# A change to a kernel

A Trainium2 kernel in Tile. Each change is traced through the code before it is run; then its result is given, and at the end why.

## The inputs

From the reference program:

~~~python
D_MODEL = 1024
BATCH = 1
SEQ = 256
DEPTH = 2
GRID_W = 64
CTX_LEN = 256
HEAD_DIM = 64
N_BRANCH = 4
BRANCH_W = 256
MLA_HEADS = 4
MLA_NOPE = 64
MLA_ROPE = 32
MLA_V = 64
MLA_Q_RANK = 256
MLA_KV_RANK = 256
ML_HEADS = 4
ML_HEAD_DIM = 64
ML_CHUNK = 128
WG_HEADS = 4
WG_KV_HEADS = 2
WINDOW = 128
Q_BLOCK = 128
FN_GROUPS = 4
FN_GROUP_W = 64
D_FF = 2816
ROPE_BASE = 10000.0
EPS = 1e-6
IN_SPLITS = (MLA_Q_RANK, MLA_KV_RANK, MLA_ROPE,
             ML_HEADS * ML_HEAD_DIM, ML_HEADS * ML_HEAD_DIM, ML_HEADS * ML_HEAD_DIM, ML_HEADS * ML_HEAD_DIM, 4 * ML_HEADS,
             WG_HEADS * HEAD_DIM, WG_KV_HEADS * HEAD_DIM, WG_KV_HEADS * HEAD_DIM,
             FN_GROUPS * FN_GROUP_W)
D_IN = sum(IN_SPLITS)
kernel_name = "hybrid_dit_mla_mlstm_swa_fnet"
_drawn_inputs = setup_inputs
def setup_inputs(seed: int = 0) -> dict:
    key = jax.random.key(seed)
    ks = jax.random.split(key, 32)
    f32 = jnp.float32
    L, D = DEPTH, D_MODEL
    def nrm(k, shape, scale=1.0):
        return jax.random.normal(k, shape, f32) * scale
    def gain(k, shape):
        return 1.0 + nrm(k, shape, 0.05)
    f_bias = jnp.linspace(3.0, 6.0, ML_HEADS, dtype=f32)
    b_ml_gates = jnp.concatenate([
        nrm(ks[14], (L, ML_HEADS), 0.1),
        f_bias + nrm(ks[15], (L, ML_HEADS), 0.1),
        nrm(ks[16], (L, ML_HEADS), 0.1),
        f_bias + nrm(ks[17], (L, ML_HEADS), 0.1)], axis=-1)
    return {
        "x": nrm(ks[0], (BATCH, SEQ, D)),
        "c": nrm(ks[1], (BATCH, D)),
        "ctx": nrm(ks[2], (BATCH, CTX_LEN, D)),
        "c_ctx": nrm(ks[3], (D,)),
        "w_mod": nrm(ks[4], (L, D, 6 * D), 0.5 * D ** -0.5),
        "b_mod": nrm(ks[5], (L, 6 * D), 0.02),
        "g_pre_mix": gain(ks[6], (L, D)),
        "g_post_mix": gain(ks[7], (L, D)),
        "g_pre_ffn": gain(ks[8], (L, D)),
        "g_post_ffn": gain(ks[9], (L, D)),
        "w_in": nrm(ks[10], (L, D, D_IN), D ** -0.5),
        "g_qa": gain(ks[11], (L, MLA_Q_RANK)),
        "w_uq": nrm(ks[12], (L, MLA_Q_RANK, MLA_HEADS * (MLA_NOPE + MLA_ROPE)), MLA_Q_RANK ** -0.5),
        "g_kva": gain(ks[13], (L, MLA_KV_RANK)),
        "w_ukv": nrm(ks[18], (L, MLA_KV_RANK, MLA_HEADS * (MLA_NOPE + MLA_V)), MLA_KV_RANK ** -0.5),
        "w_ml_conv": nrm(ks[19], (L, 3, 2 * ML_HEADS * ML_HEAD_DIM), 3 ** -0.5),
        "b_ml_gates": b_ml_gates,
        "wg_sink": nrm(ks[20], (L, WG_HEADS), 0.5),
        "w_gate": nrm(ks[21], (L, N_BRANCH, D, D), D ** -0.5),
        "b_gate": nrm(ks[22], (L, N_BRANCH, D), 0.02),
        "w_branch": nrm(ks[23], (L, N_BRANCH, BRANCH_W, D), BRANCH_W ** -0.5),
        "w_out": nrm(ks[24], (L, D, D), D ** -0.5),
        "w_up": nrm(ks[25], (L, D, 2 * D_FF), D ** -0.5),
        "w_ffn_conv": nrm(ks[26], (L, 3, D_FF), 3 ** -0.5),
        "b_ffn_conv": nrm(ks[27], (L, D_FF), 0.02),
        "w_down": nrm(ks[28], (L, D_FF, D), D_FF ** -0.5),
    }
def setup_inputs(seed=0):
    import zlib
    import numpy as np
    out = dict(_drawn_inputs(seed))
    spreads = {}
    factors = {'g_post_ffn': 2.732,
     'g_qa': 8.0,
     'g_kva': 8.0,
     'wg_sink': 8.0,
     'b_gate': 8.0,
     'b_ffn_conv': 7.67}
    for name, (base, spread) in spreads.items():
        noise = np.random.default_rng([zlib.crc32(name.encode()), seed]).standard_normal(out[name].shape)
        drawn = base * np.exp(spread * noise) if base else spread * noise
        out[name] = jnp.asarray(drawn.astype(out[name].dtype))
    for name, factor in factors.items():
        out[name] = (out[name] * factor).astype(out[name].dtype)
    return out
~~~

## The kernel

This version passes the check below. Parts that the changes do not touch are left out, as marked.

~~~python
# ... lines 1 to 4 stand in the diff
from concourse import mybir
from concourse._compat import with_exitstack
F32 = mybir.dt.float32
F32R = mybir.dt.float32r
BF16 = mybir.dt.bfloat16
I32 = mybir.dt.int32
AF = mybir.ActivationFunctionType
ALU = mybir.AluOpType
AX = mybir.AxisListType
D = 1024
KT = D // 128
SEQ = 256
CTX = 256
T = CTX + SEQ
NT = T // 128
L = 2
D_FF = 2816
NF = D_FF // 128
GRID_W = 64
EPS = 1e-6
BIG = 1e30
MLA_SCALE = 96.0 ** -0.5
WG_SCALE = 0.125
V_BMOD, V_GPRE, V_GPOST, V_GPREF, V_GPOSTF = 0, 48, 56, 64, 72
V_GQA, V_GKVA, V_MLCONV, V_BGATE = 80, 82, 84, 96
V_FCONV, V_FB, V_MLB, V_SINK, V_N = 128, 194, 216, 232, 236
C_ID, C_ONE, C_DFT, C_CC, C_CS = 0, 128, 256, 768, 896
C_WCOS, C_WSIN, C_MCOS, C_MSIN = 1024, 1280, 1536, 1792
C_TU, C_TL, C_K = 2048, 2176, 2304
# ... lines 34 to 39 stand in the diff
def constants():
    c = np.zeros((128, C_N), np.float64)
    i = np.arange(128)
    c[:, C_ID:C_ID + 128] = np.eye(128)
    c[:, C_ONE:C_ONE + 128] = 1.0
    n = np.arange(256)
    ang = 2 * np.pi * ((n[:, None] * n[None, :]) % 256) / 256
    dft = np.concatenate([np.cos(ang)[:, 0:129], np.sin(ang)[:, 1:128]], 1) / 16
# ... lines 48 to 50 left out
    for g in range(2):
        s = slice(64 * g, 64 * g + 64)
# ... lines 53 to 63 left out
    wc, ws = tables(16)
    mc, msn = tables(8)
    for g in range(2):
        c[64 * g:64 * g + 64, C_WCOS:C_WCOS + 256] = wc
        c[64 * g:64 * g + 64, C_WSIN:C_WSIN + 256] = ws
# ... lines 69 to 82 left out
def pack(x, c, ctx, c_ctx, w_mod, b_mod, g_pre_mix, g_post_mix, g_pre_ffn, g_post_ffn,
         w_in, g_qa, w_uq, g_kva, w_ukv, w_ml_conv, b_ml_gates, wg_sink,
         w_gate, b_gate, w_branch, w_out, w_up, w_ffn_conv, b_ffn_conv, w_down):
    A = {}
    A["x"] = np.concatenate([ctx[0], x[0]], 0).T.reshape(KT, 128, T).transpose(1, 0, 2)
    A["c"] = np.stack([fm(c[0]), fm(c_ctx)], -1).reshape(128, 16)
    A["consts"] = constants()
    w = w_mod.reshape(L, KT, 128, 48, 4, 32)
    w = np.concatenate([w[:, :, :, a:b] for a, b in ((0, 4), (8, 12), (4, 8), (12, 48))], 3).reshape(L, KT, 128, 6, 8, 4, 32)
    A["wmod"] = w.transpose(0, 3, 1, 2, 5, 4, 6).reshape(L, 6, KT, 128, 1024)
    gates = np.concatenate([b_ml_gates[:, 0:4], b_ml_gates[:, 8:12], b_ml_gates[:, 4:8], b_ml_gates[:, 12:16]], 1)
    A["vecs"] = np.concatenate([
# ... lines 95 to 97 left out
        fm(w_ffn_conv).transpose(0, 2, 1, 3).reshape(L, 128, 3 * NF), fm(b_ffn_conv),
# ... lines 99 to 101 left out
    seg = [w_in[:, :, o[i]:o[i + 1]] for i in range(12)]
    wq = seg[8]
    fmc = np.concatenate([seg[0], seg[1], seg[3], seg[4], seg[6],
                          wq[:, :, 0:64], wq[:, :, 128:192], wq[:, :, 64:128], wq[:, :, 192:256], seg[9]], 2)
    A["win"] = tiles_fm(fmc)
    g = seg[7]
    g = np.concatenate([g[:, :, 0:4], g[:, :, 8:12], g[:, :, 4:8], g[:, :, 12:16]], 2)
    for n, t in (("wta", np.concatenate([seg[5], seg[10], g, seg[2]], 2)), ("wtb", seg[11])):
        A[n] = t.reshape(L, KT, 128, -1).transpose(0, 2, 1, 3).reshape(L, 128, -1)
# ... lines 111 to 113 left out
    for h in range(4):
        nope, rope = q[:, :, :, h, :64], q[:, :, :, h, 64:]
        heads.append(np.concatenate([nope, rope, zz] if h % 2 == 0 else [rope, zz, nope], 3))
# ... lines 117 to 123 left out
    up = tiles_fm(w_up).reshape(L, 2, NF, 128, 1024)
# ... lines 125 to 127 left out
class Net:
    def __init__(self, ctx, tc, A, dbg=None):
        self.tc, self.nc, self.A, self.dbg = tc, tc.nc, A, dbg
# ... lines 131 to 134 left out
        self.hp = pool("hp", bufs=16)
        self.tp = pool("tp", bufs=6)
        self.sp = pool("sp", bufs=3)
        self.dp = pool("dp", bufs=2, space=bass.MemoryType.DRAM)
        self.ps = pool("ps", bufs=4, space=bass.MemoryType.PSUM)
        self.n = 0
    def nm(self, s):
        self.n += 1
        return f"{s}_{self.n}"
    def u(self, shape, dt=F32):
        return self.up.tile([128] + list(shape), dt, tag="u", name=self.nm("u"))
    def t2(self, shape, dt=F32, tag="t2", bufs=None):
        tag = {"kwg": "kr", "P": "pp", "PT": "pp", "ytm": "pp", "dg": "pp", "yt": "pp", "cv": "pp"}.get(tag, tag)
        bufs = {"t2": 8, "rs": 2, "kr": 2, "pp": 5, "tg": 2}[tag]
        return self.tp.tile([128] + list(shape), dt, tag=tag, name=self.nm(tag), bufs=bufs)
    def sm(self, shape, tag, dt=F32, bufs=3):
        return self.sp.tile([128] + list(shape), dt, tag=tag, name=self.nm(tag), bufs=bufs)
    def pg(self, shape):
        return self.ps.tile([128] + list(shape), F32, tag="g", name=self.nm("pg"), bufs=3)
    def pa(self, shape):
        return self.ps.tile([128] + list(shape), F32, tag="a", name=self.nm("pa"), bufs=5)
    def pf(self, shape):
        self.turn = not getattr(self, "turn", False)
        return self.pa(shape) if self.turn else self.pg(shape)
    def weights(self, src, cols, ahead=False):
# ... lines 160 to 167 left out
        held = self.held > 0
# ... lines 169 to 177 left out
        for i, (ah, al, bh, bl) in enumerate(pairs):
# ... lines 179 to 183 left out
        for _ in self.mm3_steps(out, pairs):
            pass
    def gemm_steps(self, out, w, x, cols, k0=0, m=128, ms=128, off=0):
        wh, wl = w
        pairs = []
        for k, (xh, xl) in enumerate(x):
            s = slice(off + (k0 + k) * ms, off + (k0 + k) * ms + m)
            pairs.append((wh[:, s], wl[:, s], xh[:, cols], xl[:, cols]))
        return self.mm3_steps(out, pairs)
    def gemm(self, *args, **kw):
        for _ in self.gemm_steps(*args, **kw):
            pass
    def fill(self, us):
        self.owed = min(self.owed, 0) + us * 2400
        while self.owed > 0 and self.fillers:
            try:
                self.owed -= next(self.fillers[0])
            except StopIteration:
                self.fillers.pop(0)
    def finish(self, f):
        while f in self.fillers:
            self.fill(1)
        self.owed = 0
    def gemm_tm(self, outs, x, ws, n, kg):
        steps = []
        for tt, out in outs:
            cols = slice(tt * 128, tt * 128 + 128)
            pairs = []
            for k, (xh, xl) in enumerate(x):
                s = slice((k % kg) * n, (k % kg) * n + n)
                pairs.append((k // kg, s, xh[:, cols], xl[:, cols]))
            steps.append(self.mm3_steps(out, ((xh, xl, ws[i][0][:, s], ws[i][1][:, s]) for i, s, xh, xl in pairs), len(pairs)))
        return zip(*steps, strict=True)
    def split(self, hi, lo, src, scale=None):
        nc = self.nc
        if scale is None:
            nc.scalar.copy(hi, src)
            nc.vector.tensor_tensor(lo, src, hi.bitcast(F32), op=ALU.subtract)
        else:
            nc.scalar.activation(hi, src, AF.Copy, scale=scale)
            nc.vector.scalar_tensor_tensor(lo, src, scale, hi.bitcast(F32), op0=ALU.mult, op1=ALU.subtract)
    def stack_q(self, dst, src, cols):
        nc = self.nc
        for i in range(2):
            own, oth = slice(64 * i, 64 * i + 64), slice(64 - 64 * i, 128 - 64 * i)
            nc.scalar.copy(dst[own, i, cols], src[own, cols])
            nc.vector.tensor_tensor(dst[oth, i, cols], src[own, cols], dst.bitcast(F32)[own, i, cols], op=ALU.subtract)
    def stack_k(self, hi, lo, src, cols):
        nc = self.nc
        for i in range(2):
            own, oth = slice(64 * i, 64 * i + 64), slice(64 - 64 * i, 128 - 64 * i)
            nc.scalar.copy(hi[own, i, cols], src[own, cols])
            nc.scalar.copy(hi[oth, i, cols], src[own, cols])
            nc.vector.tensor_tensor(lo[own, cols], src[own, cols], hi.bitcast(F32)[own, i, cols], op=ALU.subtract)
    def rsqrt(self, v):
        nc = self.nc
        stt, tt, ts = nc.vector.scalar_tensor_tensor, nc.vector.tensor_tensor, nc.vector.tensor_scalar
        y, s, nh, a, e, t, z, b, r = (self.sm([16], f"n{i}", bufs=3 if i == 8 else 1)[:v.shape[0], :v.shape[-1]] for i in range(9))
        ts(y.bitcast(I32), v.bitcast(I32), -0.5, float(0x5f3759df), op0=ALU.mult, op1=ALU.add)
        tt(a, y, y, op=ALU.mult)
        ts(s, y, 0.375, None, op0=ALU.mult)
        tt(e, a, v, op=ALU.mult)
        ts(nh, v, -0.5, None, op0=ALU.mult)
        stt(t, e, -10.0 / 3.0, e, op0=ALU.add, op1=ALU.mult)
        stt(z, t, 5.0, s, op0=ALU.add, op1=ALU.mult)
        tt(a, z, z, op=ALU.mult)
        tt(b, a, nh, op=ALU.mult)
        stt(r, b, 1.5, z, op0=ALU.add, op1=ALU.mult)
        return r
    def spread(self, r):
        n = r.shape[-1]
        ps = self.pa([T])
# ... lines 256 to 258 left out
    def sums(self, out, parts, n):
        prev = None
        for j in range(n):
            for i, p in enumerate(parts):
                ins = self.nc.tensor.matmul(out[:, j:j + 1], p[:, j * 128:j * 128 + 128], self.one[:, 0:1], start=i == 0, stop=i == len(parts) - 1)
                if i == 0:
                    self.chain(ins, prev)
            prev = (ins.ins if hasattr(ins, "ins") else ins).name
    def squares(self, tiles, cols):
# ... lines 268 to 270 left out
        for i in range(0, len(tiles), 2):
            a, b = self.t2([w]), self.t2([w])
            nc.scalar.activation(a, tiles[i][:, cols], AF.Square)
            nc.scalar.activation(b, tiles[i + 1][:, cols], AF.Square)
            nc.vector.tensor_tensor(a, a, b, op=ALU.add)
            part.append(a)
        return part
    def rstd(self, tiles, cols, room):
        n = (cols.stop - cols.start) // 128
        part = self.squares(tiles, cols)
        room(0)
        ps = self.pa([NT])
        self.sums(ps, part, n)
        room(1)
        v = self.sm([16], "nv", bufs=1)[:, :n]
        self.nc.vector.tensor_scalar(v, ps[:, :n], 1.0 / (128 * len(tiles)), EPS, op0=ALU.mult, op1=ALU.add)
        return self.spread(self.rsqrt(v))
    def new_pair(self):
# ... lines 289 to 301 stand in the diff
                nc.vector.tensor_scalar(t[:, cs], t[:, cs], a, s, op0=ALU.mult, op1=ALU.add)
# ... lines 303 to 363 stand in the diff
            nc.vector.tensor_tensor(q[0:32], q[0:32], r[0:32], op=ALU.mult)
            nc.vector.scalar_tensor_tensor(v2, q[0:32], 1.0 / D, v2, op0=ALU.mult, op1=ALU.add)
# ... lines 366 to 389 stand in the diff
            (queue or nc.gpsimd).dma_start(out=t, in_=self.xd[:, m:m + n, c0:])
            self.xt.append(t)
            self.x += [t[:, i] for i in range(n)]
    def spill(self, m, c0, c1):
        n = 2 * T // (T - c0)
        if m % n == n - 1:
            self.nc.gpsimd.dma_start(out=self.xd[:, m - n + 1:m + 1, c1:], in_=self.xt[m // n][:, :, c1 - c0:])
    def start(self):
        nc, A = self.nc, self.A
# ... lines 399 to 401 left out
        self.xms = self.cp.tile([128, T // 32], F32, tag="xms", name="xms")
        self.cs = self.cp.tile([128, KT, 32], F32, tag="cs", name="cs")
# ... lines 404 to 406 left out
        self.xd = A["x"]
        self.load_x(0, nc.sync)
        nc.vector.memset(self.cs, 0.0)
        nc.scalar.activation(self.cs[:, :, 0:2], cin.rearrange("p (k t) -> p k t", t=2), AF.Silu)
        self.one = self.k[:, C_ONE:C_ONE + 128]
        self.ident = self.k[:, C_ID:C_ID + 128]
    def start2(self):
        nc, A = self.nc, self.A
        nc.sync.dma_start(out=self.k[:, 256:], in_=A["consts"][:, 256:C_K])
        wm = self.t2([T])
# ... lines 417 to 427 left out
    def kc(self, o, n, p=slice(0, 128)):
        return self.k[p, o:o + n]
    def mod_rounds(self, l, rounds, queue):
        nc = self.nc
        if rounds[0] == 0:
            self.mods[l] = self.cp.tile([128, 48, 2], F32, tag=f"mod{l}", name=f"mod{l}")
        mods = self.mods[l]
        todo = [(r, k) for r in rounds for k in range(KT)]
        loaded = []
        def load():
            if todo:
                r, k = todo.pop(0)
                st = self.u([4, 256])
                queue.dma_start(out=st, in_=self.A["wmod"][l, r, k].rearrange("p (g n) -> p g n", g=4))
                loaded.append((r, k, st))
        def steps():
            b = self.vec[l][:, V_BMOD:V_BMOD + 48].unsqueeze(2).to_broadcast([128, 48, 2])
            while loaded or todo:
                if not loaded:
                    load()
                r, k, st = loaded.pop(0)
                if k == 0:
                    ps = self.pa([256])
                for g in range(4):
                    nc.tensor.matmul(ps[32 * g:32 * g + 32], self.cs[:, k], st[:, g], start=k == 0, stop=k == KT - 1)
                if k == KT - 1:
                    tr = self.t2([256], tag="kr")
                    nc.vector.transpose(tr, ps)
                    src = tr.rearrange("p (t c) -> p t c", c=32)[:, :, 0:2]
                    if r < 2:
                        src = src.rearrange("p (s m) t -> p s m t", s=2)
                        for s in range(2):
                            o = slice(8 * s + 4 * r, 8 * s + 4 * r + 4)
                            nc.vector.tensor_tensor(mods[:, o], src[:, s], b[:, o], op=ALU.add)
                    else:
                        o = slice(8 * r, 8 * r + 8)
                        nc.vector.tensor_tensor(mods[:, o], src, b[:, o], op=ALU.add)
                load()
                yield 1200
        return steps(), load
    def gain(self, l, seg, vcol, plus_one, name, ms=(0, KT), o=None):
        nc = self.nc
        if o is None:
            o = self.cp.tile([128, KT, 2], F32, tag=f"{name}{l}", name=f"{name}{l}")
        n = ms[1] - ms[0]
        g = self.vec[l][:, vcol + ms[0]:vcol + ms[1]].unsqueeze(2).to_broadcast([128, n, 2])
        src = self.mods[l][:, seg * 8 + ms[0]:seg * 8 + ms[1]]
        dst = o[:, ms[0]:ms[1]]
        if plus_one:
            nc.vector.scalar_tensor_tensor(dst, src, 1.0, g, op0=ALU.add, op1=ALU.mult)
        else:
            nc.vector.tensor_tensor(dst, src, g, op=ALU.mult)
        return o
    def shift(self, l, seg):
        return self.mods[l][:, seg * 8:seg * 8 + 8]
    def rope(self, dst, src, cos, sin, perm):
# ... lines 484 to 487 left out
        full = self.t2([w])
        t = full[self.rows]
        nc.vector.stream_shuffle(t, src, perm)
        nc.vector.tensor_tensor(t, t, sin, op=ALU.mult)
        nc.vector.tensor_tensor(dst, src, cos, op=ALU.mult)
        nc.vector.tensor_tensor(dst, dst, t, op=ALU.add)
    def win(self, l, t, h, cols):
        w = self.weights(self.A["win"][l, t], 1024)
        ps = self.pg([T])
        self.gemm(ps[:, cols], w, h, cols)
        return ps
    def win_steps(self, l, t, h, cols):
        w = self.weights(self.A["win"][l, t], 1024)
        ps = self.pg([T])
        yield from self.gemm_steps(ps[:, cols], w, h, cols)
        return ps
# ... lines 504 to 512 stand in the diff
        self.vwg = self.cp.tile([128, NT, 2, 65], F32, tag="vwg", name=self.nm("vwg"))
        self.gt = self.cp.tile([128, NT, 16], F32, tag="gt", name=self.nm("gt"))
        self.krt = self.u([NT, 3, 32])
        self.fu = self.u([NT, 256])
        nc.gpsimd.memset(self.vml[:, :, :, 64:65], 1.0)
        nc.gpsimd.memset(self.vwg[:, :, :, 64:65], 1.0)
        nc.gpsimd.memset(self.krt[:, :, 1], 0.0)
        for _ in self.tm_steps:
            pass
        for tt, ps in enumerate(self.tm):
            nc.scalar.copy(self.vml[:, tt, :, 0:64], ps[:, 0:256].rearrange("p (h d) -> p h d", h=4))
            nc.vector.tensor_copy(self.vwg[:, tt, :, 0:64], ps[:, 256:384].rearrange("p (h d) -> p h d", h=2))
            nc.vector.tensor_tensor(self.gt[:, tt], ps[:, 384:400], self.vec[l][:, V_MLB:V_MLB + 16], op=ALU.add)
            nc.vector.tensor_copy(self.krt[:, tt, 0:3:2], ps[:, 400:432].unsqueeze(1).to_broadcast([128, 2, 32]))
        w = self.wtm[4:] + [self.tm_weights(l, 5)]
        for tt in range(c0 // 128, NT):
            ps = self.pf([T])
            for _ in self.gemm_tm([(tt, ps[:, :NB])], h, w, NB, KB):
                pass
            nc.scalar.copy(self.fu[:, tt], ps[:, :NB])
    def newy(self):
        return self.u([2, T], F32R), self.u([2, T], F32R)
    def fnet(self, l, c0):
# ... lines 536 to 539 left out
        for si, (cs, _) in enumerate(self.streams(c0)):
            for f in range(2):
                ps = self.pa([T])
                for k in range(2):
                    nc.tensor.matmul(ps[:, :256], self.fu[:, cs.start // 128 + k, f * 128:f * 128 + 128],
                                     self.kc(C_DFT + 256 * k, 256), start=k == 0, stop=k == 1)
                nc.scalar.copy(a[:, f, si], ps[:, 0:129])
                nc.vector.tensor_copy(b[:, f, si], ps[:, 129:256])
                self.fill(0.6)
        yield
        for f in range(2):
            pa, pb = self.pa([2, 129]), self.pa([2, 127])
            c = slice(c0, T)
            nc.tensor.matmul(pa[:, 0:n], self.kc(C_CC, 128), a[:, f, 0:n], start=True, stop=True)
            nc.tensor.matmul(pb[:, 0:n], self.kc(C_CS, 128), b[:, f, 0:n], start=True, stop=True)
            ca, y = self.t2([2, 129]), self.t2([2, 256])
            nc.scalar.copy(ca[:, 0:n], pa[:, 0:n])
            nc.scalar.copy(y[:, 0:n, 0:129:128], ca[:, 0:n, 0:129:128])
            nc.vector.tensor_tensor(y[:, 0:n, 1:128], ca[:, 0:n, 1:128], pb[:, 0:n], op=ALU.add)
            nc.vector.tensor_tensor(y[:, 0:n, 129:256], ca[:, 0:n, 1:128][:, :, ::-1], pb[:, 0:n][:, :, ::-1], op=ALU.subtract)
            self.split(yh[:, f, c], yl[:, f, c], y[:, 0:n].rearrange("p s t -> p (s t)"))
            self.fill(1.3)
        yield yh, yl
    def chain(self, ins, prev):
        if prev is not None:
            self.tc.add_manual_dep(ins.ins if hasattr(ins, "ins") else ins, prev, mybir.DependencyInfo(
                mybir.DependencyClass.NoSync, mybir.DependencyReason.DATA), reason="one accumulation at a time in a bank")
    def pv(self, O, j, lhs, rhs, prev):
        n = len(lhs)
        for i in range(n):
            ins = self.nc.tensor.matmul(O[:, j], lhs[i], rhs[i], start=i == 0, stop=i == n - 1)
            if i == 0:
                self.chain(ins, prev)
        return (ins.ins if hasattr(ins, "ins") else ins).name
    def to_fm(self, ytm, tt, y, mul=None):
        nc = self.nc
        yh, yl = y
        cs = slice(tt * 128, tt * 128 + 128)
        ps = self.pa([2, 128])
        for f in range(2):
            nc.tensor.transpose(ps[:, f], ytm[:, f * 128:f * 128 + 128], self.ident)
        if mul is not None:
            t = self.t2([2, 128])
            nc.vector.tensor_tensor(t, ps, mul[:, :, cs], op=ALU.mult)
            ps = t
        self.split(yh[:, :, cs], yl[:, :, cs], ps)
    def attend(self, tts, score, v_of, scale, y, room, sinks=None, masks=None):
        nc = self.nc
        tiles = {}
        def scores(tt, h):
            n = T if tt >= 2 else CTX
            S = self.pa([T])
            m = masks is not None and tt >= 2
            ops = score(h, slice(tt * 128, tt * 128 + 128), slice(0, n))
            for i, (q, k) in enumerate(ops):
# ... lines 595 to 598 left out
            nm, nb = self.sm([1], "nm"), self.sm([1], "nbias")
            nc.vector.tensor_reduce(nm, S[:, :n], axis=AX.X, op=ALU.max, negate=True)
            if sinks is None:
                nc.vector.tensor_scalar(nb, nm, scale, None, op0=ALU.mult)
            else:
                nc.vector.tensor_scalar(nb, nm, scale, sinks[0][:, h:h + 1], op0=ALU.mult, op1=ALU.min)
            P = self.t2([T], tag="P")
# ... lines 606 to 643 left out
        for it in items + [None] * 3:
            new = scores(*it) + it if it else None
# ... lines 646 to 662 left out
    def mla(self, l, h, c0):
        nc = self.nc
        allc = slice(0, T)
        oc = slice(c0, T)
# ... lines 667 to 683 left out
        for tt in range(NT):
# ... lines 685 to 700 left out
        for tt in range(NT):
# ... lines 702 to 719 left out
        rs = [slice(0, 96), slice(0, 128)]
# ... lines 721 to 728 left out
        allc, oc = slice(0, T), slice(c0, T)
# ... lines 730 to 739 left out
        ps = yield from self.win_steps(l, 12, h, allc)
# ... lines 741 to 760 left out
    def conv3(self, dst, ps, segs, w, bias=None):
        nc = self.nc
        kw = {} if bias is None else {"bias": bias}
        cs = slice(segs[0].start, segs[-1].stop)
# ... lines 765 to 770 left out
    def mlstm_gates(self, l):
# ... lines 772 to 785 left out
        steps = [
# ... lines 787 to 797 left out
        for i, (o, lt, r) in enumerate(steps):
            ins = mm(o, lt, r, start=i == 0, stop=i == len(steps) - 1)
# ... lines 800 to 807 left out
        for tt in range(NT):
# ... lines 809 to 838 left out
    def mlstm_qk(self, l, h, c0):
# ... lines 840 to 845 left out
        for i in range(4):
            segs = segs_q if i < 2 else segs_k
# ... lines 848 to 866 left out
        oc = slice(c0, T)
# ... lines 868 to 872 left out
    def mlstm(self, l, h, c0):
        nc = self.nc
        allc, oc = slice(0, T), slice(c0, T)
# ... lines 876 to 914 left out
        def scores(hd, W):
            rows = slice(64 * (hd % 2), 64 * (hd % 2) + 64)
            for j in range(NT):
# ... lines 918 to 922 left out
                for d in range(2):
# ... lines 924 to 931 left out
                    for a, c in merged:
                        cs = slice(a * 128, c * 128)
                        w = wcols(W, d, j, a, c)
                        nc.vector.scalar_tensor_tensor(w, ps[:, cs], 0.125, w, op0=ALU.mult, op1=ALU.mult)
                self.fill(room[1])
        def values(hd, W):
            parts = []
            for d in range(2):
                O = self.pa([NT, 65])
                prev = None
                for tt in range(q0, NT):
                    js = [j for j in range(NT) if j == tt or any(a <= tt < c for a, c in full[d][j])]
                    prev = self.pv(O, tt, [wcols(W, d, j, tt, tt + 1) for j in js],
                                   [self.vml[:, j, hd] for j in js], prev)
                rec = self.sm([NT], "mrec")
                parts.append((O, rec))
            return parts
        def norms(hd, parts):
            ts = slice(q0, NT)
            for d, (O, rec) in enumerate(parts):
                den, ab = self.sm([NT], "mden"), self.sm([NT], "mab")
# ... lines 953 to 956 left out
            n = NT - q0
            dst = ytm[:, ts, hd * 64:hd * 64 + 64]
            t = self.t2([NT, 64], tag="yt")
# ... lines 960 to 962 left out
            nc.vector.tensor_tensor(dst, dst, t[:, ts], op=ALU.add)
        Q, KH, KL = self.mlqk
        room = (4.0, 0.8, 2.0) if ctx_out else (2.0, 0.4, 1.5)
        self.fill(3)
        W = decays(0)
        for hd in range(4):
            self.fill(room[0])
# ... lines 970 to 972 left out
            self.fill(room[2])
# ... lines 974 to 977 left out
        self.fillers.append(self.window_qk(l, h, c0))
        self.fill(room[2])
        y = self.newy()
        for tt in range(q0, NT):
            self.to_fm(ytm[:, tt], tt, y, mul=self.og)
            self.fill(1)
        self.finish(self.fillers[-1])
        return y
    def merge(self, l, s, h, y, c0, first):
        nc = self.nc
        oc = slice(c0, T)
        hb = self.hb
        yy = [(y[0][:, i], y[1][:, i]) for i in range(2)]
        for m in range(KT):
            w = self.weights(self.A["wgate"][l, s * KT + m], 1024)
            if m % 4 == 0:
                wb = self.weights(self.A["wbr"][l, s, m // 4], 1024)
            pg = self.pg([T])
            yield from self.gemm_steps(pg[:, oc], w, h, oc)
            tg = self.t2([T], tag="tg", bufs=2)
            nc.scalar.activation(tg[:, oc], pg[:, oc], AF.Tanh, scale=0.5, bias=hb[:, s * KT + m:s * KT + m + 1])
            self.between()
            pp = self.pg([T])
            yield from self.gemm_steps(pp[:, oc], wb, yy, oc, ms=512, off=128 * (m % 4))
            if first:
                nc.vector.scalar_tensor_tensor(self.acc[:, m, oc], tg[:, oc], 1.0, pp[:, oc], op0=ALU.add, op1=ALU.mult)
            else:
                nc.vector.scalar_tensor_tensor(tg[:, oc], tg[:, oc], 1.0, pp[:, oc], op0=ALU.add, op1=ALU.mult)
                nc.vector.tensor_tensor(self.acc[:, m, oc], self.acc[:, m, oc], tg[:, oc], op=ALU.add)
    def mixer(self, l, h, c0):
        nc = self.nc
        oc = slice(c0, T)
        self.acc = self.cp.tile([128, KT, T], F32, tag="acc", name=self.nm("acc"))
# ... lines 1011 to 1014 left out
        self.fillers += [self.mlstm_og(l, h, c0), self.merge(l, 0, h, ya, c0, False)]
        ym = self.mlstm(l, h, c0)
        self.fillers.append(self.merge(l, 1, h, ym, c0, False))
        yw = self.window(l, h, c0)
        self.fillers.append(self.merge(l, 2, h, yw, c0, False))
        self.finish(self.fillers[-1])
        if self.dbg:
            for n, y in (("yf", yf), ("ya", ya), ("ym", ym), ("yw", yw)):
                for i, p in enumerate("hl"):
                    self.dbg(f"{n}{p}{l}", y[i].bitcast(F32)[:, :, oc])
        al = []
        for m in range(KT):
            a = self.new_pair()
            self.split(a[0][:, oc], a[1][:, oc], self.acc[:, m, oc], scale=0.5)
# ... lines 1029 to 1037 stand in the diff
                load()
# ... lines 1039 to 1058 stand in the diff
            p = []
            for i in range(2):
                w = self.weights(self.A["wup"][l, j, i], 1024)
                p.append(self.pf([T]))
                self.gemm(p[i][:, oc], w, h, oc)
            pa, pv = p
        cv = self.t2([T], tag="cv")
        self.conv3(cv, pa, segs, [vec[:, V_FCONV + NF * i + j:V_FCONV + NF * i + j + 1] for i in range(3)],
# ... lines 1067 to 1070 left out
    def ffn(self, l, h, c0, more):
        nc = self.nc
        oc = slice(c0, T)
        segs = [cs for cs, _ in self.streams(c0)]
        self.acc = self.cp.tile([128, KT, T], F32, tag="acc", name=self.nm("acc"))
        j0 = 0
        for n in FG:
            g = []
            for j in range(j0, j0 + n):
                g.append(self.u([2, T], F32R))
                self.ffn_up(l, h, j, g[-1], segs)
                if j == AHEAD - 1 and self.fillers:
                    self.finish(self.fillers[-1])
            if j0 == 0:
# ... lines 1085 to 1103 stand in the diff
            while self.queue:
                try:
                    next(self.queue[0])
                    break
                except StopIteration:
                    self.queue.pop(0)
    def run(self):
        nc = self.nc
        self.start()
        self.queue, self.fillers, self.owed, self.held, self.mods = [], [], 0, 0, {}
        part = self.squares(self.x, slice(0, T))
        ps = self.pa([T])
# ... lines 1116 to 1122 stand in the diff
        mod, load = self.mod_rounds(0, (0, 1), nc.sync)
        for _ in range(8):
            load()
        for r in range(2):
            for k in range(KT):
                next(mod)
                if r == 1 and 3 < k:
                    next(self.tm_steps)
            ms = (4 * r, 4 * r + 4)
# ... lines 1132 to 1140 stand in the diff
        for l in range(L):
            last = l == L - 1
            c0 = CTX if last else 0
            if self.dbg:
                for k in range(KT):
                    self.dbg(f"hh{l}_{k}", h[k][0].bitcast(F32))
            al = self.mixer(l, h, c0)
            while self.queue:
                self.between()
            mod, load = self.mod_rounds(1, (4, 5) if last else (0, 1), nc.sync)
            self.fillers = [mod]
            with self.tc.manual_schedule(engines={mybir.EngineType.SP}):
                h = self.channel(l, al, c0, load)
# ... lines 1154 to 1198 stand in the diff
    with tc.manual_schedule(engines={mybir.EngineType.PE}):
        Net(ctx, tc, A, dbg).run()
def kernel(**inputs):
    import concourse.bacc as bacc
    from concourse.bass_utils import run_bass_kernel_spmd
    arrays = pack(**{k: np.asarray(v) for k, v in inputs.items()})
    nc = bacc.Bacc("TRN2", target_bir_lowering=False, num_devices=1)
    A = {k: nc.dram_tensor(k, v.shape, mybir.dt.from_np(v.dtype), kind="ExternalInput").ap() for k, v in arrays.items()}
    A["out"] = nc.dram_tensor("out", (KT, 128, SEQ), F32, kind="ExternalOutput").ap()
# ... lines 1208 to 1212 left out
~~~

## The check

Each version is built for the chip and then run in the instruction-level simulator with its race detector on. The run must end, and the outputs must be finite and agree with the reference within bounds. A version can fail by a data race, a semaphore race, a deadlock, NaN or inf, wrong values, a read of memory that it has not written, or a refusal by the build. The simulator fills memory that was never written with NaN and refuses most reads of bytes that still belong to an earlier tile. Tile gives a tile its slot at its first write; tiles of one tag take their slots in the order in which the code first writes them, while other ready work may be reordered; a deadlock over slots is found when the kernel is built.

## Change 1, to the kernel above

~~~diff
--- before.py
+++ after.py
@@ -1,4 +1,5 @@
 from contextlib import ExitStack, nullcontext
+from itertools import chain
 import numpy as np
 import concourse.bass as bass
 import concourse.tile as tile
@@ -34,6 +35,7 @@
 C_MASK, C_N = 2304, 2816
 WMAX = 1024
 FG = (8, 7, 7)
+HOLD = (1, 3)
 NA, NB = 432, 256
 KA, KB = 2, 4
 AHEAD = 2
@@ -289,13 +291,13 @@
         return tuple(self.hp.tile([128, T], F32R, tag="h", name=self.nm(n)) for n in ("hh", "hl"))
     def new_h(self):
         return [self.new_pair() for _ in range(KT)]
-    def modulate(self, h, m, c0, r, Am, Bm, vector=False):
-        nc = self.nc
-        oc = slice(c0, T)
+    def modulate(self, h, m, segs, r, Am, Bm, vector=False):
+        nc = self.nc
+        oc = self.span(segs)
         hi, lo = h[m]
         t = self.t2([T])
-        nc.vector.tensor_tensor(t[:, oc], self.x[m], r, op=ALU.mult)
-        for cs, b in self.streams(c0):
+        nc.vector.tensor_tensor(t[:, oc], self.xcols(m, oc), r[:, oc], op=ALU.mult)
+        for cs, b in segs:
             a, s = Am[:, m, b:b + 1], Bm[:, m, b:b + 1]
             nc.scalar.activation(hi[:, cs], t[:, cs], AF.Identity, scale=a, bias=s)
             if vector:
@@ -303,61 +305,65 @@
             else:
                 nc.scalar.activation(t[:, cs], t[:, cs], AF.Identity, scale=a, bias=s)
         nc.vector.tensor_tensor(lo[:, oc], t[:, oc], hi.bitcast(F32)[:, oc], op=ALU.subtract)
-    def post_tile(self, src, m, c0, G, more):
-        nc = self.nc
-        oc = slice(c0, T)
+    def post_tile(self, src, m, segs, G, more):
+        nc = self.nc
+        oc = self.span(segs)
         yg = self.acc[:, m, oc]
-        new = [self.t2([T])[:, oc] for _ in range(3 if more else 1)]
-        nc.scalar.activation(new[0], src[:, oc], AF.Square)
-        for cs, b in self.streams(c0):
+        new = [self.t2([T]) for _ in range(3 if more else 1)]
+        sq, xy, yy = [t[:, oc] for t in new] if more else (new[0][:, oc], None, None)
+        nc.scalar.activation(sq, src[:, oc], AF.Square)
+        for cs, b in segs:
             act = nc.scalar.activation(self.acc[:, m, cs], src[:, cs], AF.Identity, scale=G[:, m, b:b + 1])
         if more:
-            act = nc.scalar.activation(new[2], yg, AF.Square)
-            (nc.gpsimd if m == KT - 1 else nc.vector).tensor_tensor(new[1], self.x[m], yg, op=ALU.mult)
+            act = nc.scalar.activation(yy, yg, AF.Square)
+            (nc.gpsimd if m == KT - 1 else nc.vector).tensor_tensor(xy, self.xcols(m, oc), yg, op=ALU.mult)
         if m == 0:
             self.run3 = new
         elif m < KT - 1:
-            for a, b in zip(self.run3, new):
-                nc.vector.tensor_tensor(a, a, b, op=ALU.add)
+            for p, q in zip(self.run3, new):
+                nc.vector.tensor_tensor(p[:, oc], p[:, oc], q[:, oc], op=ALU.add)
         else:
-            self.last3 = new
-            self.act = getattr(act, "ins", act)
-            self.held = 3
+            self.last3 = [t[:, oc] for t in new]
+            if oc.stop == T:
+                self.act = getattr(act, "ins", act)
+                self.held = 3
     def post_sums(self, parts, first):
         for i, p in parts:
             o = self.s12[32 * i - 32:32 * i] if i else self.s0
             self.nc.tensor.matmul(o[:, :p.shape[-1]], self.one[:, :o.shape[0]], p, start=first, stop=not first)
-    def post_runs(self):
+    def post_runs(self, segs):
         self.s0, self.s12 = self.pa([T]), self.pa([T])
-        self.post_sums(enumerate(self.run3), True)
+        self.post_sums(enumerate([t[:, self.span(segs)] for t in self.run3]), True)
     def fold(self, ps, w):
         p = ps.shape[0]
         tr = self.t2([w])[:p]
         self.nc.vector.transpose(tr, ps[:, :w])
         return tr.rearrange("p (j r) -> p j r", r=32)[:, :, 0]
-    def unfold(self, r):
+    def unfold(self, r, o):
         J = r.shape[-1]
-        o = self.t2([T], tag="rs")[:, :32 * J]
         self.nc.vector.transpose(o.rearrange("p (j r) -> p j r", r=32), r.unsqueeze(2).to_broadcast([128, J, 32]))
-        return o
-    def post_end(self, c0, more):
-        nc = self.nc
-        w = T - c0
+    def post_end(self, segs, more):
+        nc = self.nc
+        oc = self.span(segs)
+        final = oc.stop == T
+        w = oc.stop - oc.start
         J = w // 32
         small = lambda t: self.sm([16], t, bufs=1)[:, :J]
         v, p, q, r4 = small("nv"), small("np"), small("nq"), small("nr")
-        v2 = self.xms[0:32, c0 // 32:]
+        v2 = self.xms[0:32, oc.start // 32:oc.stop // 32]
         parts = list(enumerate(self.last3))
-        self.fill(0.4)
+        if final:
+            self.fill(0.4)
         self.post_sums(parts[:1], False)
         self.post_sums(parts[1:], False)
-        self.fill(3)
+        if final:
+            self.fill(3)
         with self.tc.manual_schedule(engines={mybir.EngineType.DVE}):
             nc.vector.tensor_scalar(v, self.fold(self.s0, w), 1.0 / D, EPS, op0=ALU.mult, op1=ALU.add)
+            r = self.rsqrt(v)
+            self.unfold(r, self.rb[:, oc])
             if not more:
-                return self.unfold(self.rsqrt(v)), None
-            r = self.rsqrt(v)
-            rb = self.unfold(r)
+                return
             s = self.fold(self.s12[0:64], w)
             nc.vector.tensor_tensor(p[32:64], s[32:64], r[32:64], op=ALU.mult)
             nc.vector.scalar_tensor_tensor(q[0:32], s[0:32], 2.0, p[32:64], op0=ALU.mult, op1=ALU.add)
@@ -366,24 +372,35 @@
             r2 = self.rsqrt(v2)
             for i in range(4):
                 nc.vector.tensor_copy(r4[32 * i:32 * i + 32], r2)
-            rx = self.unfold(r4)
-        return rb, rx
-    def residual(self, m, c0, rb):
-        oc = slice(c0, T)
-        t = self.t2([T])
-        self.nc.gpsimd.tensor_tensor(t[:, oc], self.acc[:, m, oc], rb, op=ALU.mult)
-        ins = (self.nc.gpsimd if m == 0 else self.nc.vector).tensor_tensor(self.x[m], self.x[m], t[:, oc], op=ALU.add)
+            self.unfold(r4, self.rx[:, oc])
+    def closing(self, ws, product, segs, G, more):
+        self.rb, self.rx = (self.t2([T], tag="rs") for _ in range(2))
+        for i, seg in enumerate(segs):
+            cs = seg[0]
+            for m, w in ws:
+                ps = self.pg([T])
+                for k, _ in enumerate(product(ps, m, w, cs)):
+                    if i and m == ws[0][0] and k == 5:
+                        self.post_end(segs[i - 1:i], more)
+                    if m == KT - 1 and k == 5:
+                        self.post_runs([seg])
+                self.post_tile(ps if product.direct else self.acc[:, m], m, [seg], G, more)
+    def residual(self, m, segs):
+        oc = self.span(segs)
+        t, x = self.t2([T]), self.xcols(m, oc)
+        self.nc.gpsimd.tensor_tensor(t[:, oc], self.acc[:, m, oc], self.rb[:, oc], op=ALU.mult)
+        ins = (self.nc.gpsimd if m == 0 else self.nc.vector).tensor_tensor(x, x, t[:, oc], op=ALU.add)
         if m == 0:
             self.res = getattr(ins, "ins", ins)
+    def span(self, segs):
+        return slice(segs[0][0].start, segs[-1][0].stop)
+    def xcols(self, m, oc):
+        return self.x[m][:, oc.start - self.xc0:oc.stop - self.xc0]
     def streams(self, c0):
         return [(slice(s, s + 256), 1 if s == 0 else 0) for s in (0, 256) if s >= c0]
-    def new_pair(self):
-        return tuple(self.hp.tile([128, T], F32R, tag="h", name=self.nm(n)) for n in ("hh", "hl"))
-    def new_h(self):
-        return [self.new_pair() for _ in range(KT)]
     def load_x(self, c0, queue=None):
         nc = self.nc
-        self.x, self.xt = [], []
+        self.x, self.xt, self.xc0 = [], [], c0
         n = 2 * T // (T - c0)
         for m in range(0, KT, n):
             t = self.u([n, T - c0])
@@ -504,9 +521,10 @@
     def tm_weights(self, l, i, ahead=False):
         name, n, kg, i = ("wta", NA, KA, i) if i < 4 else ("wtb", NB, KB, i - 4)
         return self.weights(self.A[name][l][:, kg * i * n:kg * (i + 1) * n], kg * n, ahead)
-    def tm_start(self, h):
+    def tm_start(self, h, abreast):
         self.tm = [self.pf([T]) for _ in range(NT)]
-        self.tm_steps = self.gemm_tm([(tt, ps[:, :NA]) for tt, ps in enumerate(self.tm)], h, self.wtm, NA, KA)
+        tiles = [(tt, ps[:, :NA]) for tt, ps in enumerate(self.tm)]
+        self.tm_steps = chain.from_iterable(self.gemm_tm(tiles[i:i + abreast], h, self.wtm, NA, KA) for i in range(0, NT, abreast))
     def token_major(self, l, h, c0):
         nc = self.nc
         self.vml = self.u([NT, 4, 65])
@@ -1029,9 +1047,14 @@
             al.append(a)
         return al
     def project(self, l, al, c0, G, load):
+        segs = self.streams(c0)
         oc = slice(c0, T)
         room = 4 if c0 == 0 else 6
         self.ahead = [[None, None] for _ in range(AHEAD)]
+        ws = []
+        def product(ps, m, w, cs):
+            return self.gemm_steps(ps[:, cs], w, al, cs)
+        product.direct = True
         for m in range(KT):
             w = self.weights(self.A["wout"][l, m], 1024)
             if m >= KT - room:
@@ -1039,20 +1062,24 @@
             i = KT - 2 - 2 * AHEAD
             if i <= m < KT - 2:
                 self.ahead[(m - i) // 2][(m - i) % 2] = self.weights(self.A["wup"][l, (m - i) // 2, (m - i) % 2], 1024, True)
-            ps = self.pf([T])
-            for k, _ in enumerate(self.gemm_steps(ps[:, oc], w, al, oc)):
-                if m == KT - 1 and k == KT - 2:
-                    self.post_runs()
-            self.post_tile(ps, m, c0, G, True)
+            if m < KT - HOLD[len(segs) - 1]:
+                ps = self.pf([T])
+                for _ in product(ps, m, w, oc):
+                    pass
+                self.post_tile(ps, m, segs, G, True)
+            else:
+                ws.append((m, w))
+        self.closing(ws, product, segs, G, True)
     def ffn_up(self, l, h, j, g, segs):
         nc = self.nc
         vec = self.vec[l]
         oc = slice(segs[0].start, segs[-1].stop)
         if j == 0:
             self.first = [[self.pf([T]) for _ in w] for w in self.ahead]
-            steps = [self.gemm_steps(p[:, oc], w, h, oc) for ps, ws in zip(self.first, self.ahead) for p, w in zip(ps, ws)]
-            for _ in zip(*steps, strict=True):
-                self.fill(0.5)
+            for cs in segs:
+                steps = [self.gemm_steps(p[:, cs], w, h, cs) for ps, ws in zip(self.first, self.ahead) for p, w in zip(ps, ws)]
+                for _ in zip(*steps, strict=True):
+                    self.fill(0.5)
         if j < AHEAD:
             pa, pv = self.first[j]
         else:
@@ -1085,19 +1112,28 @@
                 G = self.gain(l, 5, V_GPOSTF, False, "G2")
             if j0 + n == NF:
                 self.load_x(c0)
+            x = [(t[:, 0], t[:, 1]) for t in g]
+            def product(ps, m, w, cs):
+                yield from self.gemm_steps(ps[:, cs], w, x, cs)
+                y = self.acc[:, m, cs]
+                if j0 == 0:
+                    nc.scalar.copy(y, ps[:, cs])
+                else:
+                    nc.vector.tensor_tensor(y, y, ps[:, cs], op=ALU.add)
+            product.direct = False
+            final = j0 + n == NF
+            ws = []
             for m in range(KT):
-                ps = self.pf([T])
                 w = self.weights(self.A["wdn"][l, m][:, 128 * j0:128 * (j0 + n)], 128 * n)
-                for k, _ in enumerate(self.gemm_steps(ps[:, oc], w, [(t[:, 0], t[:, 1]) for t in g], oc)):
-                    if j0 + n == NF and m == KT - 1 and k == n - 2:
-                        self.post_runs()
-                y = self.acc[:, m]
-                if j0 == 0:
-                    nc.scalar.copy(y[:, oc], ps[:, oc])
+                if not final or m < KT - HOLD[len(segs) - 1]:
+                    for _ in product(self.pf([T]), m, w, oc):
+                        pass
+                    if final:
+                        self.post_tile(self.acc[:, m], m, self.streams(c0), G, more)
                 else:
-                    nc.vector.tensor_tensor(y[:, oc], y[:, oc], ps[:, oc], op=ALU.add)
-                if j0 + n == NF:
-                    self.post_tile(y, m, c0, G, more)
+                    ws.append((m, w))
+            if final:
+                self.closing(ws, product, self.streams(c0), G, more)
             j0 += n
     def between(self, n=1):
         for _ in range(n):
@@ -1116,7 +1152,8 @@
         for i, p in enumerate(part):
             nc.tensor.matmul(ps, self.one, p, start=i == 0, stop=i == len(part) - 1)
         nc.vector.tensor_scalar(self.xms, self.fold(ps, T), 1.0 / D, EPS, op0=ALU.mult, op1=ALU.add)
-        rb = self.unfold(self.rsqrt(self.xms))
+        rb = self.t2([T], tag="rs")
+        self.unfold(self.rsqrt(self.xms), rb)
         h = self.new_h()
         A = None
         self.wtm = []
@@ -1132,9 +1169,9 @@
             A, B = self.gain(0, 1, V_GPRE, True, "A1", ms, A), self.shift(0, 0)
             self.wtm += [self.tm_weights(0, i, i >= 3) for i in ((0, 1), (2, 3, 4))[r]]
             for m in range(*ms):
-                self.modulate(h, m, 0, rb, A, B, True)
+                self.modulate(h, m, self.streams(0), rb, A, B, True)
             if r == 0:
-                self.tm_start(h)
+                self.tm_start(h, NT)
         self.start2()
         mod, load = self.mod_rounds(0, (2, 3, 4, 5), nc.gpsimd)
         self.queue = [mod]
@@ -1154,45 +1191,52 @@
     def channel(self, l, al, c0, load):
         nc = self.nc
         last = l == L - 1
+        segs = self.streams(c0)
         G = self.gain(l, 2, V_GPOST, False, "G1")
         self.load_x(c0)
         self.project(l, al, c0, G, load)
         h = self.new_h()
-        rb, rx = self.post_end(c0, True)
-        if last:
-            self.fill(0.49 * KT)
         A, B = self.gain(l, 4, V_GPREF, True, "A2"), self.shift(l, 3)
         self.xd = self.dp.tile([128, KT, T], F32, tag="xd", name=self.nm("xd"))
-        for m in range(KT):
-            self.residual(m, c0, rb)
-            self.modulate(h, m, c0, rx, A, B)
-            self.spill(m, c0, c0)
+        for seg in segs:
+            if seg is segs[-1]:
+                self.post_end([seg], True)
+                if last:
+                    self.fill(0.49 * KT)
+            for m in range(KT):
+                self.residual(m, [seg])
+                self.modulate(h, m, [seg], self.rx, A, B)
+                if seg is segs[-1]:
+                    self.spill(m, c0, c0)
         self.ffn(l, h, c0, not last)
-        if not last:
-            self.wtm = [self.tm_weights(l + 1, i, True) for i in range(2)]
-            mod, load = self.mod_rounds(1, (2, 3), nc.sync)
-            self.fillers = [mod]
-            load()
-        rb, rx = self.post_end(c0, not last)
-        if not last:
-            A, B = self.gain(l + 1, 1, V_GPRE, True, "A1"), self.shift(l + 1, 0)
-            h = self.new_h()
+        if last:
+            self.post_end(segs, False)
+            for m in range(KT):
+                self.residual(m, segs)
+                nc.sync.dma_start(out=self.A["out"][m], in_=self.x[m])
+            return None
+        self.wtm = [self.tm_weights(l + 1, i, True) for i in range(2)]
+        mod, load = self.mod_rounds(1, (2, 3), nc.sync)
+        self.fillers = [mod]
+        load()
+        h = self.new_h()
+        A, B = self.gain(l + 1, 1, V_GPRE, True, "A1"), self.shift(l + 1, 0)
         self.xd = self.dp.tile([128, KT, T], F32, tag="xd", name=self.nm("xd"))
-        for m in range(KT):
-            self.residual(m, c0, rb)
-            if last:
-                nc.sync.dma_start(out=self.A["out"][m], in_=self.x[m])
-            else:
-                self.modulate(h, m, c0, rx, A, B)
-                self.spill(m, c0, CTX)
-                if m == 0:
-                    self.wtm += [self.tm_weights(l + 1, i) for i in (2, 3, 4)]
-        if not last:
-            self.tm_start(h)
-            for _ in range(KT):
-                next(self.tm_steps)
-                self.fill(0.5)
-            self.finish(self.fillers[-1] if self.fillers else None)
+        for seg in segs:
+            if seg is segs[-1]:
+                self.post_end([seg], True)
+            for m in range(KT):
+                self.residual(m, [seg])
+                self.modulate(h, m, [seg], self.rx, A, B)
+                if seg is segs[-1]:
+                    self.spill(m, c0, CTX)
+                    if m == 0:
+                        self.wtm += [self.tm_weights(l + 1, i) for i in (2, 3, 4)]
+        self.tm_start(h, 2)
+        for _ in range(2 * KT):
+            next(self.tm_steps)
+            self.fill(0.5)
+        self.finish(self.fillers[-1] if self.fillers else None)
         return h
 @with_exitstack
 def tile_net(ctx: ExitStack, tc: tile.TileContext, A, dbg=None):
~~~

### Trace

1. Hunks in diff order.
- `chain` import; `HOLD = (1, 3)`.
- `modulate`, `post_tile`: take `segs`, use `span`, `xcols`; tag `t2`.
- `post_runs`, `unfold`, `post_end`: per segment; `self.rb`, `self.rx`, `self.xms` columns; tags `a`, `rs`, `t2`.
- `closing`: new; runs the last tiles once per stream; tags `g`, `rs`.
- `residual`, `span`, `xcols`, `xc0`; a second copy of `new_pair`/`new_h` removed.
- `tm_start(h, abreast)`: token tiles in groups, chained lazily.
- `project`: last `HOLD` tiles go through `closing`, holding their weights.
- `ffn_up`: the four `first` tiles filled per stream.
- `ffn`: `product` closure, `closing`.
- `run`: `rb` tile passed to `unfold`.
- `channel`: per-stream loops; `gain`, `shift`, `new_h` and the fills change places.

2. `modulate` and `xcols`. In `run`, `load_x(0)` sets `xc0` to 0, so `self.x[m][:, 0:512]` is the whole tile. In layer 1, c0 = 256, x tiles are 256 wide and `oc` is 256:512, giving 0:256. `r[:, oc]` is now taken from a 512-wide `rb` or `rx`; `unfold(..., self.rb[:, oc])` writes exactly those columns, J = 8 for a 256-wide segment. Indices agree.

3. Can `t2` (8 slots) block? Layer 0, `closing`: `run3` holds 3, `last3` of stream 0 holds 3, and `post_end` folds take up to 2. The next `post_tile` needs 3 more. `last3` is released by `self.post_sums(parts[:1], False)` and its partner, which PE meets inside tile m=5 of stream 1, before that `post_tile`. No cycle. In `channel`, while stream 0 is modulated, `run3` has already been consumed by `post_runs` of stream 1, leaving 3 held and 5 free.

4. PSUM. Tag `a`: `s0` and `s12` of stream 0 are read by the folds before stream 1's pair is first written at m=7, k=5. Even both pairs and one `mod` bank make 5. Tag `g`: three tiles m=5,6,7, each evacuated by `post_tile` or by the tail of `product`; stream 1's m=5 needs the slot of stream 0's m=5, released by ACT work that depends on nothing later. `k == 5` exists for 8 pairs and for n = 7, if one step is yielded per pair; the replaced tests `KT - 2` and `n - 2` imply that.

5. `first` in `ffn_up`: each bank gets columns 0:256 with start to stop, then 256:512. The second group's start clears the bank's written-bits but not its data, as the Trainium skill's PSUM page states. The first group has finished by then, so nothing more is accumulated there.

6. Tag `rs` (2): `run`'s `rb` dies after the first modulations; `closing` takes two. The FFN's pair is first written after the previous pair's last reads. In the last FFN `rx` is never written and never read.

7. Weights: `project` in layer 0 now holds wout 5, 6, 7 and four `wup` sets at once, which needs seven sets. The depth of that pool and the body of `weights` are left out, so this cannot be decided.

8. `tm_start`: the generator expression reads `self.wtm` when first advanced. In `run` the list is extended in place by `+=`, and four `next` calls use k = 0..3, pieces 0 and 1, already present. In `channel`, 2 * KT = 16 steps cover two groups of 8; the ninth `next` exhausts the first strict zip cleanly. Sound.

9. `channel`, the moved lines. Before: `rb, rx = self.post_end(c0, True)`, then `if last: self.fill(0.49 * KT)`, then `A, B = self.gain(l, 4, V_GPREF, True, "A2"), self.shift(l, 3)`. After: the `gain` line stands directly behind `h = self.new_h()`, ahead of `post_end` and its fills. Question: who writes the bytes of segment 4 in `self.mods[l]` before this read?

10. Layer 0: `mod_rounds(0, (2, 3, 4, 5), nc.gpsimd)` goes into `self.queue`, and `while self.queue: self.between()` drains it before `channel`. `mods[0]` is complete there.

11. Layer 1: `mods[1]` gets rounds (0, 1) in layer 0's `ffn`, rounds (2, 3) at the end of layer 0's `channel`, and rounds (4, 5) from `self.mod_rounds(1, (4, 5) if last else (0, 1), nc.sync)`, made just before `channel` as the only filler. Round 4 writes `o = slice(8 * r, 8 * r + 8)`, that is 32:40, in its step k = 7, the eighth step. `gain(l, 4, ...)` reads `self.mods[l][:, 32:40]`. So eight filler steps have to be traced before it.

12. Count them in the old order. Each step costs 1200. `fill(0.4)`: 960, one step, owed -240. `fill(3)`: 6960, six steps, owed -240. `fill(3.92)`: about 9168, eight steps. Total 15, so round 4 was written before the read. That extra fill supplied the eighth step.

13. Count them in the new order. In layer 1, segs has one entry; `HOLD[0]` is 1. `project` calls `load()`, which only starts weight DMAs, and `closing`, whose `if i and ...` never fires for i = 0. Neither `post_tile` nor `post_runs` fills. A fill hidden in `mm3_steps` is not plausible: fillers such as `merge` run through it, and advancing a running generator raises an error. So zero steps of round 4 precede the read.

14. Could the scheduler move the read behind the later write? Dependencies follow program order: the read comes first, so the later `tensor_tensor(mods[:, o], ...)` is a write after read and must wait for it. `mod1` is a distinct `cp` tile already holding its slot through rounds 0 to 3, so the build has an address; columns 32:40 of it have never been written.

15. Consequence. `scalar_tensor_tensor(dst, src, 1.0, g, op0=ALU.add, op1=ALU.mult)` makes A2 from NaN-filled memory. `modulate` uses it as the activation scale in layer 1, so `h` and then the outputs are NaN. `shift(l, 3)` is safe: round 3 was finished at the end of layer 0's `channel`.

16. Other moves: `gain(l + 1, 1, ...)` reads segment 1, from rounds 0 and 1, finished in `ffn` by `j == AHEAD - 1`. `G2` in layer 1 reads segment 5, and that finish precedes it too. Only A2 in layer 1 is early.

17. Weighing: the seven held weight sets stay open but only possible; the early read of `mods[1]` segment 4 occurs on every schedule. The bytes belong to the tile itself, so no ownership refusal is expected; NaN fill should flow into A2 and be caught as a non-finite value. The forecast is NaN, with an unwritten-read report as the nearest alternative label.

Verdict before the run: it produces NaN or inf (chance of passing: 4 in 100).

### Result

The version read memory that it had not written, or went out of bounds.

~~~text
RuntimeError: Attempt to read data for sbuf tensor mod1_4145 (id: 669) accessed memory that's uninitialized
~~~

## Trying a fix

Steps 9 to 13 found this: `mod1_4145` is `mods[1]`, and A2's `gain` reads its unwritten columns 32:40 in layer 1. The read must follow `post_end` and `self.fill(0.49 * KT)`, yet precede layer 0's first `modulate`, so it belongs in the first pass over `segs`.

~~~diff
--- before.py
+++ after.py
@@ -1197,5 +1197,4 @@
         self.project(l, al, c0, G, load)
         h = self.new_h()
-        A, B = self.gain(l, 4, V_GPREF, True, "A2"), self.shift(l, 3)
         self.xd = self.dp.tile([128, KT, T], F32, tag="xd", name=self.nm("xd"))
         for seg in segs:
@@ -1204,4 +1203,6 @@
                 if last:
                     self.fill(0.49 * KT)
+            if seg is segs[0]:
+                A, B = self.gain(l, 4, V_GPREF, True, "A2"), self.shift(l, 3)
             for m in range(KT):
                 self.residual(m, [seg])
~~~

Layer 1 has one segment, so its fills run 1, 6 and 8 steps before the read; round 4 needs only eight. Layer 0 computes A2 once, before stream 0's `modulate`, from the complete `mods[0]`. No tile or slot is added. The remaining risk is a later fault in layer 1 that the stopped run hid, such as its last `closing`; the passing build makes that the smaller weight. Chance of passing: 88 in 100.

The patched version passed the check.

The run confirms that nothing in the check stops layer 1 any longer; the patched version was not run on a chip. The patch cures the fault: round 4's write now precedes the `gain` read. It gives up only the early place of that line in layer 1, while layer 0 still has it ahead of the last `post_end`. No other printed `gain` needs mending. No run tested the other hunks one by one.

## Why change 1 failed

The deciding rule, that the bytes a Vector instruction reads, as `gain` does here, must be written earlier in program order, is from the code and the message: an ordering kept by dependencies cannot bring a later write ahead of a read. Before the change the `gain` line stood behind `post_end` and `fill(0.49 * KT)`, and their steps protected it. A chip would be harmed too (not run): by that order `A2` is built from leftover bytes and scales layer 1's `modulate`.

The trace in hindsight. The cause was found, but the form of the failure was missed. Steps 9 to 14 decided it; the 15 steps and columns 32:40 recount correctly.

Step 17 is false in "NaN fill should flow into A2 and be caught as a non-finite value": the read itself was refused as uninitialized. Step 15's "the outputs are NaN" fails likewise.

Step 4's "released by ACT work" holds only for `project`. In the last FFN group `product` reads the bank with `nc.vector.tensor_tensor`, so the Vector engine releases that slot; the failure did not turn on this.

Step 7 rested on left-out lines; the patched version keeps those holds and passes, which settles the seven sets for the check. Step 13's remark on `mm3_steps` was a guess; the message fits it, but shows only that fewer than eight steps came before the read.

To carry over. When a read is moved across calls that advance background generators, such as `fill`, count the generator steps before the read and compare with the step that writes those columns, per layer. Then ask whether the checker refuses the unwritten read itself before any NaN can travel.
